# A change to a kernel

A Trainium2 kernel in raw Bass. Each change is traced through the code before it is run; then its result is given, and at the end why.

## The inputs

From the reference program:

~~~python
D_MODEL = 2048
BATCH = 1
SEQ = 256
DEPTH = 2
GRID_W = 64
CTX_LEN = 256
HEAD_DIM = 128
A_Q_HEADS = 8
A_KV_HEADS = 2
B_Q_HEADS = 8
B_KV_HEADS = 2
WINDOW = 128
ATTN_BLOCK = 128
ROPE_THETA = 10000.0
AXIS_DIM = HEAD_DIM // 2
Q_WIDTH = (A_Q_HEADS + B_Q_HEADS) * HEAD_DIM
KV_WIDTH = (A_KV_HEADS + B_KV_HEADS) * HEAD_DIM
ATTN_IN_WIDTH = Q_WIDTH + 2 * KV_WIDTH
HYENA_ORDER = 2
HYENA_IN_WIDTH = (HYENA_ORDER + 1) * D_MODEL
SHORT_CONV = 3
FILTER_EMB = 33
FILTER_HIDDEN = 64
DECAY_TARGET = 1e-2
FAST_DECAY_PCT = 0.3
SLOW_DECAY_PCT = 1.5
MAX_DECAY = math.log(DECAY_TARGET) / FAST_DECAY_PCT
MIN_DECAY = math.log(DECAY_TARGET) / SLOW_DECAY_PCT
D_FF = 4 * D_MODEL
N_MOD = 6
N_ATTN_LAYERS = (DEPTH + 1) // 2
N_HYENA_LAYERS = DEPTH // 2
EPS = 1e-6
kernel_name = 'hybrid_swa_axial_hyena_dit_block'
_drawn_inputs = setup_inputs
def setup_inputs(seed: int = 0) -> dict:
    key = jax.random.key(seed)
    ks = iter(jax.random.split(key, 40))
    def nrm(shape, scale):
        return scale * jax.random.normal(next(ks), shape, jnp.float32)
    D = D_MODEL
    NA = N_ATTN_LAYERS
    NH = N_HYENA_LAYERS
    return {
        'x': nrm((BATCH, SEQ, D), 1.0),
        'c': nrm((BATCH, D), 1.0),
        'ctx': nrm((BATCH, CTX_LEN, D), 1.0),
        'c_ctx': nrm((D,), 1.0),
        'mod_w': nrm((DEPTH, D, N_MOD * D), 0.5 * D ** -0.5),
        'mod_b': nrm((DEPTH, N_MOD * D), 0.01),
        'norm_mix_g': 1.0 + nrm((DEPTH, D), 0.02),
        'norm_mlp_g': 1.0 + nrm((DEPTH, D), 0.02),
        'attn_w_in': nrm((NA, D, ATTN_IN_WIDTH), D ** -0.5),
        'attn_w_out': nrm((NA, Q_WIDTH, D), Q_WIDTH ** -0.5),
        'attn_sink': nrm((NA, A_Q_HEADS), 1.0),
        'attn_q_norm': 1.0 + nrm((NA, HEAD_DIM), 0.02),
        'attn_k_norm': 1.0 + nrm((NA, HEAD_DIM), 0.02),
        'hy_w_in': nrm((NH, D, HYENA_IN_WIDTH), D ** -0.5),
        'hy_b_in': nrm((NH, HYENA_IN_WIDTH), 0.01),
        'hy_conv_w': nrm((NH, SHORT_CONV, HYENA_IN_WIDTH), SHORT_CONV ** -0.5),
        'hy_conv_b': nrm((NH, HYENA_IN_WIDTH), 0.01),
        'hy_f_w1': nrm((NH, FILTER_EMB, FILTER_HIDDEN), FILTER_EMB ** -0.5),
        'hy_f_b1': nrm((NH, FILTER_HIDDEN), 0.1),
        'hy_f_freq1': 1.0 + nrm((NH, FILTER_HIDDEN), 0.02),
        'hy_f_w2': nrm((NH, FILTER_HIDDEN, FILTER_HIDDEN), FILTER_HIDDEN ** -0.5),
        'hy_f_b2': nrm((NH, FILTER_HIDDEN), 0.1),
        'hy_f_freq2': 1.0 + nrm((NH, FILTER_HIDDEN), 0.02),
        'hy_f_w3': nrm((NH, FILTER_HIDDEN, HYENA_ORDER * D), FILTER_HIDDEN ** -0.5),
        'hy_skip': nrm((NH, HYENA_ORDER, D), 0.5),
        'hy_w_out': nrm((NH, D, D), D ** -0.5),
        'hy_b_out': nrm((NH, D), 0.01),
        'mlp_w1': nrm((DEPTH, D, D_FF), D ** -0.5),
        'mlp_w2': nrm((DEPTH, D_FF, D), D_FF ** -0.5),
        'final_g': 1.0 + nrm((D,), 0.02),
    }
def setup_inputs(seed=0):
    import zlib
    import numpy as np
    out = dict(_drawn_inputs(seed))
    spreads = {}
    factors = {'norm_mix_g': 2.884,
     'norm_mlp_g': 4.523,
     'attn_sink': 64.0,
     'attn_q_norm': 8.0,
     'attn_k_norm': 8.0,
     'hy_b_in': 12.164,
     'hy_conv_b': 12.977,
     'hy_f_freq1': 4.704,
     'hy_f_freq2': 5.087,
     'hy_b_out': 200.0,
     'final_g': 24.79}
    for name, (base, spread) in spreads.items():
        noise = np.random.default_rng([zlib.crc32(name.encode()), seed]).standard_normal(out[name].shape)
        drawn = base * np.exp(spread * noise) if base else spread * noise
        out[name] = jnp.asarray(drawn.astype(out[name].dtype))
    for name, factor in factors.items():
        out[name] = (out[name] * factor).astype(out[name].dtype)
    return out
~~~

## The kernel

This version passes the check below. Parts that the changes do not touch are left out, as marked.

~~~python
import math
from contextlib import ExitStack
import numpy as np
import concourse.bass as bass
from concourse import mybir
P = 128
D = 2048
TOK = 256
KB = D // P
D_FF = 4 * D
GRID_W = 64
HEAD = 128
THETA = 10000.0
WINDOW = 128
EPS = 1e-6
QSCALE = HEAD ** -0.5
HEADS = 16
A_HEADS = 8
# ... lines 19 to 25 left out
NFREQ = 256
N_MOD = 6
UNIT_KB = 4
# ... lines 29 to 35 stand in the diff
ACT = mybir.ActivationFunctionType
ALU = mybir.AluOpType
AX = mybir.AxisListType
ds = bass.ds
# ... lines 40 to 47 left out
IDENT, SWAP, N_CONST = 0, P, 2 * P
COS, SIN, MASK, N_ROPE = 0, TOK, 2 * TOK, 3 * TOK
def constants():
    f32 = np.float32
    ident = np.eye(P, dtype=f32)
# ... lines 53 to 70 left out
    fwd = np.concatenate([np.cos(th), -np.sin(th)], 1).reshape(2, P, 2 * NFREQ).transpose(1, 0, 2)
    n = np.arange(TOK)[None] + TOK // 2
    ph = np.pi * (np.arange(NFREQ)[:, None] + 0.5) * n / TOK
    back = np.concatenate([np.cos(ph), -np.sin(ph)], 0) / TOK
    back = back.reshape(4, P, TOK).transpose(1, 0, 2)
# ... lines 76 to 84 left out
def build(nc, a):
    stack = ExitStack()
    def sem(name):
        return stack.enter_context(nc.semaphore(name))
    def sb(name, shape, dt=F32, scope=None):
        return (scope or stack).enter_context(nc.sbuf_tensor(name, shape, dt))
    with stack:
# ... lines 92 to 94 left out
        mod = sb("mod", [P, 2 * N_MOD * KB])
        mod_ctx = sb("mod_ctx", [P, 2 * KB])
        silu = sb("silu", [P, 2 * KB])
# ... lines 98 to 110 stand in the diff
        w_hi = sb("w_hi", [P, RING, UNIT_KB, UNIT_COLS], F32R)
        w_lo = sb("w_lo", [P, RING, UNIT_KB, UNIT_COLS], F32R)
        slab = sb("slab", [P, RING, SLAB])
        acc = sb("acc", [P, 2, SLAB])
        lo_sum = sb("lo_sum", [P, 2, 2, TOK])
        sum_sb = sb("sum_sb", [P, 2, 2, TOK])
        with ExitStack() as early:
            s = early
            hid_a, hid_k, hid_1 = (sb(n, [HID, TOK], scope=s) for n in ("hid_a", "hid_k", "hid_1"))
            hid_2 = sb("hid_2", [HID, TOK], scope=s)
            f_w = sb("f_w", [HID, 2 * HID + 4], scope=s)
            feats = sb("feats", [FILTER_EMB, TOK], scope=s)
# ... lines 123 to 132 stand in the diff
            probs = sb("probs", [P, 2, 512], scope=s)
            probs_t = sb("probs_t", [P, 2, 4, TOK], scope=s)
            q_rot = sb("q_rot", [P, 2, TOK], scope=s)
            q_sin = sb("q_sin", [P, 2, TOK], scope=s)
            k_sq = sb("k_sq", [P, 4, TOK], scope=s)
            sm = sb("sm", [P, 2, 4], scope=s)
            v = sb("v", [P, KV_HEADS, 4, HEAD], scope=s)
        lat = sb("lat", [P, KB, 2 * TOK], F32R)
        alt = sb("alt", [P, KB, 2 * TOK], F32R)
        with ExitStack() as s:
# ... lines 143 to 148 stand in the diff
            vt = sb("vt", [P, KV_HEADS, 2 * TOK], scope=s)
            rope = sb("rope", [P, N_ROPE], scope=s)
            cos_q, cos_k = sb("cos_q", [P, TOK], scope=s), sb("cos_k", [P, TOK], scope=s)
            swap_q, swap_k = sb("swap_q", [P, P], scope=s), sb("swap_k", [P, P], scope=s)
        with ExitStack() as s:
# ... lines 154 to 157 left out
            fwd = sb("fwd", [P, 2, 2 * NFREQ], scope=s)
            back = sb("back", [P, 4, TOK], scope=s)
        ps = stack.enter_context(nc.psum_tensor("ps", [P, 8, 512], F32))
        spec_dram = nc.dram_tensor("spec_dram", (8, P, 4, 512), F32, kind="Internal").ap()
        ident = const[:, IDENT:IDENT + P]
# ... lines 163 to 165 left out
        def vec(name, i=0, n=1):
            return vecs[:, ds(VECS[name] + i, n)]
        in_const, in_vecs, in_x, in_ctx = sem("in_const"), sem("in_vecs"), sem("in_x"), sem("in_ctx")
        in_fw, in_w1, in_feats, in_fwd0 = sem("in_fw"), sem("in_w1"), sem("in_feats"), sem("in_fwd0")
        in_rope = sem("in_rope")
        in_fwd, in_back = sem("in_fwd"), sem("in_back")
        in_w3 = [sem("in_w3_0"), sem("in_w3_1")]
        in_decay = [sem("in_decay_0"), sem("in_decay_1")]
        unit_landed = [sem(f"unit_landed{j}") for j in range(RING)]
        slab_landed = [sem(f"slab_landed{j}") for j in range(RING)]
        hi_ready, split_ready = sem("hi_ready"), sem("split_ready")
        units_done = sem("units_done")
# ... lines 178 to 198 stand in the diff
            "k_swapped", "k_v", "k_squared", "kq_sums", "k_spread"))
        q_swapped, q_v = sem("q_swapped"), sem("q_v")
        scores, scored_v, row_max, exp_done, prob_v, probs_turned, probs_copied = (sem(n) for n in (
            "scores", "scored_v", "row_max", "exp_done", "prob_v", "probs_turned", "probs_copied"))
        scored_w = sem("scored_w")
        head_out, head_hi, head_ready = sem("head_out"), sem("head_hi"), sem("head_ready")
        h_landed = sem("h_landed")
        turned, tok_ready, z_spec, spec_v, y_back = (sem(n) for n in (
# ... lines 207 to 209 left out
        T_Q, T_KV, T_OUT, T_MLP0 = 1, 5, 7, 11
# ... lines 211 to 214 left out
        M_KV, M_ATT = M_Q + 8, M_Q + 12
# ... lines 216 to 220 left out
        FIN_Q, FIN_KV, FIN_ATT, FIN_OUT, FIN_MLP0 = 1, 2, 3, 4, 5
        FIN_HY = FIN_MLP0 + 8
        FIN_HOUT = FIN_HY + 4
        half = SLAB // P
# ... lines 225 to 250 left out
        def pe_iter(e, T, tile, ready, ctx_tile=None):
            for n in range(8):
# ... lines 253 to 258 left out
                for kk in range(UNIT_KB):
                    kb = (n % 4) * UNIT_KB + kk
                    for fb in range(2):
                        cols = slice(fb * P, (fb + 1) * P)
                        for t, bank in ((tile, 2 * g + fb), (ctx_tile, 4 + 2 * g + fb)):
# ... lines 264 to 267 left out
                            mm = e.matmul(ps[:, bank, 0:TOK], w_lo[:, n % RING, kk, cols], t[:, kb, 0:TOK],
                                          start=False, stop=(kb == KB - 1))
                mm.then_inc(units_done, 1)
        def pe_finish(e, sl_count, fin, n_acc):
            e.wait_ge(slabs_used, 4 * sl_count + 4)
# ... lines 273 to 280 stand in the diff
            e.wait_ge(units_done, 8 * T + n - 3)
# ... lines 282 to 286 left out
        def dve_slabs(e, sl, i, j0, n):
            for slot, m4, kb, ac, _, first in sl.each(i, j0, n):
                e.wait_ge(slab_landed[slot], 16 * (m4 + 1))
                scale = silu[:, ds(kb, 1)]
                if first:
                    e.tensor_scalar(acc[:, ac], slab[:, slot], scale, None, ALU.mult).then_inc(slabs_used, 1)
                else:
                    e.wait_ge(slabs_used, 4 * m4 + slot + 5 - len(sl.halves))
                    e.scalar_tensor_tensor(acc[:, ac], slab[:, slot], scale, acc[:, ac],
# ... lines 296 to 304 stand in the diff
            def bank(self, g, part):
# ... lines 306 to 326 left out
        class KeysValues(Readout):
            def __init__(self, dst):
                self.dst = dst
            def ctx_bank(self, g, part):
                return ps[:, 4 + 2 * g:6 + 2 * g, part * TOK:(part + 1) * TOK]
            def act_head(self, e, T, g):
                self.act_wait(e, T, g)
                e.activation(lo_sum[:, g], self.bank(g, 1), ACT.Copy)
                e.activation(sum_sb[:, g], self.ctx_bank(g, 1), ACT.Copy).then_inc(lo_copied, 1)
            def dve_head(self, e, T, g):
                e.wait_ge(lo_copied, 2 * T + g + 1)
                d = self.dst[:, 2 * g:2 * g + 2, :]
                e.tensor_tensor(d[:, :, 0:TOK], self.bank(g, 0), lo_sum[:, g], ALU.add)
                e.tensor_tensor(d[:, :, TOK:2 * TOK], self.ctx_bank(g, 0), sum_sb[:, g],
                                ALU.add).then_inc(psum_free, 1)
# ... lines 342 to 427 left out
        def dve_iter(e, T, prev, cur, i, sl, finish=None):
            for n in range(8):
                dve_split(e, T, n)
                if n == 0 and prev:
                    prev.dve_tail(e, T - 1, 0)
                if n == 3:
                    if finish:
                        dve_finish(e, *finish)
                    if prev:
                        prev.dve_head(e, T - 1, 1)
                if n == 4 and prev:
                    prev.dve_tail(e, T - 1, 1)
                if n >= 4 and sl:
                    r = sl.per // 4
                    dve_slabs(e, sl, i, (n - 4) * r, r)
                if n == 7:
                    cur.dve_head(e, T, 0)
# ... lines 445 to 458 left out
        def act_stats(e, k, src, *waits):
            for w in waits:
                e.wait_ge(*w)
            for c in range(4):
                if 4 * k + c >= 2:
                    e.wait_ge(square_sums, 4 * k + c - 1)
                e.activation(sq[:, c % 2], src[:, 4 * c:4 * c + 4, :], ACT.Square).then_inc(squares, 1)
        def pe_stats(e, k):
# ... lines 467 to 481 stand in the diff
            e.wait_ge(rs_root, r + 1)
            e.tensor_tensor(Tm, Y, Y, ALU.mult).then_inc(rs_v, 1)
            e.wait_ge(rs_v, 6 * r + 3)
            e.tensor_tensor(Tm, Tm, A, ALU.mult).then_inc(rs_v, 1)
            e.wait_ge(rs_v, 6 * r + 4)
# ... lines 487 to 508 stand in the diff
                kb = 4 * c + kk
                if shift_ap is None:
                    ins = e.tensor_scalar(h[:, kk], h[:, kk], gains_ap[:, kb:kb + 1], None, ALU.mult)
                else:
                    ins = e.tensor_scalar(h[:, kk], h[:, kk], gains_ap[:, kb:kb + 1], shift_ap[:, kb:kb + 1],
                                          ALU.mult, ALU.add)
            ins.then_inc(normed, 1)
# ... lines 516 to 537 left out
        SL_KV = Slabs(0, [6], 8, M_KV)
# ... lines 539 to 547 left out
        def mod_col(layer, half_):
            return layer * N_MOD * KB + half_ * HB
# ... lines 550 to 554 left out
        def _(e):
# ... lines 556 to 561 left out
            with e.Fori(0, 2) as cc:
                for par in range(2):
                    c = 2 * cc + par
                    for j in range(16):
# ... lines 566 to 574 left out
                        if j in (4, 7):
                            name, dst, signal = (("x", x, in_x), ("ctx", xc, in_ctx))[j // 7]
                            e.dma_start(dst[:, ds(4 * c, 4), :], a[name][:, ds(4 * c, 4), :]).then_inc(signal, 16)
            sp_call(e, T_Q, 4, a["attn_w_in"], 0, 0, SL_Q)
            e.wait_ge(norm_ready, 8)
# ... lines 580 to 584 left out
            def mlp(layer, T, q_, sl_up, sl_down):
                sp_call(e, T, 4, a[f"mlp_w1_{layer}"], 0, q_ * D, sl_up)
                sp_call(e, T + 4, 4, a[f"mlp_w2_{layer}"], q_ * D, 0, sl_down)
# ... lines 588 to 596 stand in the diff
                    sp_iter(e, T_HY + 3 * c + k, a["hy_w_in"], 0, (c + part * 4) * 512, k, sl_hy(c))
                sp_slabs(e, sl_hy(c), 3, 0, 4)
                for o in range(2):
                    e.wait_ge(spec_v, 6 * (2 * c + o) + 6)
                    e.dma_start(h_spec[:], spec_dram[ds(2 * c + o, 1)].rearrange("a p f c -> (a p) f c")
# ... lines 602 to 606 left out
            for c in range(4):
                e.wait_ge(normed, 8 * 5 + 2 * c + 2)
                e.dma_start(a["y"][:, 4 * c:4 * c + 4, :], hm[:, c % 2]).then_inc(stored, 16)
                if c == 1:
                    e.wait_ge(stored, 2 * 16)
                    e.sem_inc(out_v, 1)
            e.wait_ge(stored, 4 * 16)
        @block.tensor
        def _(e):
# ... lines 616 to 622 stand in the diff
            e.wait_ge(in_feats, 16)
# ... lines 624 to 627 left out
            e.wait_ge(silu_v, 3)
            e.wait_ge(in_fwd0, 16)
            e.wait_ge(in_const, 16)
            def pe_slab(c, r):
                j = PE_SLABS[r]
                e.wait_ge(slab_landed[j % RING], 16 * (4 * c + j // RING + 1))
                pair = silu[:].rearrange("p (w k) -> p w k", w=2)[:, :, j]
                for b in range(2):
                    mm = e.matmul(ps[0:2, 4 + b, :], pair, slab[:, j % RING, b * 512:(b + 1) * 512],
                                  start=(r == 0), stop=(r == len(PE_SLABS) - 1))
                mm.then_inc(slab_free[j % RING], 1)
            with e.Fori(0, 2) as cc:
# ... lines 640 to 645 stand in the diff
                        e.wait_ge(taps_ready, 2 * c + o + 4)
                        for tb in range(2):
                            mm = e.matmul(ps[:, tb, :], hid_2[:, tb * P:(tb + 1) * P], w3[:, par, o, :],
                                          start=True, stop=True)
# ... lines 650 to 695 stand in the diff
                mm.then_inc(vt_turned, 1)
            for pr in range(2):
                e.wait_ge(tables, 5)
                for h in range(2):
                    mm = e.matmul(ps[:, 4 + pr, h * TOK:(h + 1) * TOK], swap_k[:] if pr else swap,
                                  kt[:, 2 * pr + h, 0:TOK], start=True, stop=True)
                mm.then_inc(k_swapped, 1)
            for h in range(2):
                for c in range(4):
                    e.wait_ge(k_squared, h + 1)
                    tb = (h * 4 + c) % 8
                    mm = e.matmul(ps[:, 6, tb:tb + 1], k_sq[:, 2 * h + c // 2, (c % 2) * P:(c % 2 + 1) * P],
# ... lines 708 to 727 left out
            def pe_heads(kv, n, pair):
# ... lines 729 to 736 left out
                def turn(j):
                    e.wait_ge(prob_v, 4 * n + j + 1)
                    e.wait_ge(probs_copied, 4 * n + j + 1)
                    for kc in range(4):
                        mm = e.transpose(ps[:, 3 + j % 2, kc * P:(kc + 1) * P], probs[:, j % 2, kc * P:(kc + 1) * P], ident)
                    mm.then_inc(probs_turned, 1)
                def values(h):
                    e.wait_ge(probs_copied, 4 * n + 2 * h + 2 + 2)
                    e.wait_ge(head_ready, 2 * n + h + 1)
                    for kc in range(4):
                        mm = e.matmul(ps[:, 5 + h, 0:TOK], v[:, kv, kc, :], probs_t[:, h, kc, :],
# ... lines 748 to 758 left out
                values(1)
# ... lines 760 to 765 stand in the diff
            pe_finish(e, M_MLP0, FIN_OUT, 2)
            def mlp_q(layer, q_):
                T = (T_MLP0, T_MLP1)[layer] + 8 * q_
                h0 = 32 * layer + 8 * q_
                with e.Fori(0, 4) as i:
                    pe_iter(e, T + i, lat, lambda j: (norm_ready, (9, 17)[layer] + j))
                if layer == 0:
                    pe_finish(e, M_MLP0 + 8 * q_ + 4, FIN_MLP0 + 2 * q_, 1)
                with e.Fori(0, 4) as i:
# ... lines 775 to 786 stand in the diff
                for o in range(2):
# ... lines 788 to 792 left out
                    for tb in range(2):
                        for fb in range(4):
                            mm = e.transpose(ps[:, tb, fb * P:(fb + 1) * P], u[:, 0, fb, tb * P:(tb + 1) * P], ident)
                    mm.then_inc(turned, 1)
# ... lines 797 to 802 stand in the diff
                                          start=(kb == 0), stop=(kb == 1))
                    mm.then_inc(z_spec, 1)
                    e.wait_ge(spec_v, 6 * s_ + 6 + 6)
                    if o == 0:
                        e.wait_ge(in_back, 16)
                    for fb in range(4):
                        for f in range(4):
                            mm = e.matmul(ps[:, fb // 2, (fb % 2) * TOK:(fb % 2 + 1) * TOK],
                                          y_spec[:, f, fb * P:(fb + 1) * P], back[:, f, :],
                                          start=(f == 0), stop=(f == 3))
                    mm.then_inc(y_back, 1)
                pe_finish(e, M_HY + 4 * c + 4, FIN_HY + c, 1)
                e.wait_ge(conv_v, 6 * c + 6)
            with e.Fori(0, 4) as i:
# ... lines 817 to 827 stand in the diff
            e.sem_inc(lo_copied, 2)
            e.sem_inc(spec_copied, 2)
            e.sem_inc(exp_done, 2)
            e.sem_inc(probs_copied, 2)
            e.wait_ge(in_vecs, 16)
            e.activation(silu_e[:], vec("c", 0, 2 * KB), ACT.Exp, scale=-1.0).then_inc(silu_exp, 1)
            e.wait_ge(hid_v, 7)
            e.activation(hid_1[:], hid_a[:], ACT.Sin).then_inc(hid_sin, 1)
            e.wait_ge(hid_v, 14)
# ... lines 837 to 859 stand in the diff
            act_norm(e, 1, alt)
            r = act_call(e, T_Q, 4, None, Queries)
            act_iter(e, T_KV, r, KeysValues(kt))
            act_iter(e, T_KV + 1, KeysValues(kt), KeysValues(vt))
            act_flush(e, T_KV + 1, KeysValues(vt))
            for h in range(2):
                e.wait_ge(psum_free, 2 * (T_KV + 2))
                e.activation(k_sq[:, 2 * h:2 * h + 2, :].rearrange("p a t -> p (a t)"), kt[:, 2 + h, :],
                             ACT.Square).then_inc(k_squared, 1)
# ... lines 869 to 922 left out
                act_flush(e, T + 31, Gated((G2, G4)[layer], 3, (OUT_M0, OUT_M1)[layer] + 24))
# ... lines 924 to 935 stand in the diff
                    cur = ShortConv(k, part * KB + 4 * c, 6 * c + 2 * k)
# ... lines 937 to 944 left out
                e.activation(alt[:, ds(4 * c, 4), 0:TOK], u[:, 0], ACT.Copy).then_inc(z_hi, 1)
            e.wait_ge(gains, 4)
# ... lines 947 to 957 stand in the diff
            e.sem_inc(psum_free, 2)
            e.sem_inc(slabs_used, 4)
            for j in range(RING):
# ... lines 961 to 967 stand in the diff
            e.sem_inc(head_ready, 2)
            e.sem_inc(head_out, 2)
            e.sem_inc(spec_v, 6)
            e.memset(ones[:], 1.0).then_inc(started, 1)
            e.wait_ge(silu_exp, 1)
            e.tensor_scalar(silu_e[:], silu_e[:], 1.0, None, ALU.add).then_inc(silu_v, 1)
            e.wait_ge(silu_v, 1)
            e.reciprocal(silu[:], silu_e[:]).then_inc(silu_v, 1)
            e.wait_ge(silu_v, 2)
            e.tensor_tensor(silu[:], silu[:], vec("c", 0, 2 * KB), ALU.mult).then_inc(silu_v, 1)
            def hidden_arg(n, b, fr):
# ... lines 979 to 986 left out
                for m, part in enumerate(parts):
                    e.wait_ge(hid_v, 7 * n + 3 + m)
                    e.scalar_tensor_tensor(hid_a[:], hid_k[:], -part, hid_a[:], ALU.mult, ALU.add).then_inc(hid_v, 1)
# ... lines 990 to 995 left out
            with e.Fori(0, 2) as cc:
# ... lines 997 to 1003 stand in the diff
                            o = r // 6
                            e.wait_ge(taps_mm, 2 * c + o + 5)
                            e.wait_ge(in_decay[par], 16 * (cc + 1))
                            e.tensor_tensor(taps[:, o], ps[:, 0:2, :], decay[:, par], ALU.mult).then_inc(taps_ready, 1)
                        e.wait_ge(slab_landed[j % RING], 16 * (4 * c + j // RING + 1))
                        s_ = slab[:, j % RING]
                        if r == 0:
                            e.tensor_scalar(sums[:, 0], s_, silu[:, 0:1], None, ALU.mult).then_inc(acc_ready, 1)
                            e.tensor_scalar(sums[:, 1], s_, silu[:, KB:KB + 1], None,
                                            ALU.mult).then_inc(slab_free[j % RING], 1)
                        else:
                            before = mine[r - 1]
                            e.wait_ge(acc_ready, len(mine) * c + r)
                            e.scalar_tensor_tensor(sums[:, 0], s_, silu[:, j:j + 1], sums[:, 0],
                                                   ALU.mult, ALU.add).then_inc(acc_ready, 1)
# ... lines 1019 to 1044 stand in the diff
            e.wait_ge(in_const, 16)
            qn, kn = vec("q_norm"), vec("k_norm")
# ... lines 1047 to 1050 left out
            e.tensor_scalar(neg_sink[:], vec("sink", 0, A_HEADS), -1.0, None, ALU.mult).then_inc(tables, 1)
# ... lines 1052 to 1141 left out
                    dve_heads(kv, 2 * kv + pair, pair)
            r = dve_call(e, T_OUT, 4, None, lambda i: Gated(G1, i, OUT_0), SL_OUT,
# ... lines 1144 to 1150 stand in the diff
            def mlp(layer, q_, prev, sl_up, sl_down, fin_before, fin_mid):
                T = (T_MLP0, T_MLP1)[layer] + 8 * q_
# ... lines 1153 to 1155 left out
            mlp(0, 0, None, SL_UP0, sl_mlp0(0, 1), None, (FIN_MLP0, [mod_col(0, 11)]))
            with e.Fori(1, w_ff) as q_:
                mlp(0, q_, Gated(G2, 3, OUT_M0 + 8 * (q_ - 1)), sl_mlp0(q_, 0), sl_mlp0(q_, 1),
# ... lines 1159 to 1165 stand in the diff
            dve_norm(e, 3, x, gain[:, 0:KB], mods(1, 0), lat)
            with e.Fori(0, 4) as c:
# ... lines 1168 to 1175 left out
                for o in range(2):
# ... lines 1177 to 1191 left out
                    for fb in range(4):
                        ins = e.tensor_scalar(z[:, fb], z[:, fb], vec("skip", o * KB + 4 * c + fb), None, ALU.mult)
# ... lines 1194 to 1196 left out
                    for fb in range(4):
                        ins = e.scalar_tensor_tensor(z[:, fb], ps[:, fb // 2, (fb % 2) * TOK:(fb % 2 + 1) * TOK],
                                                     rs_filter[:, ds(o * KB + 4 * c + fb, 1)], z[:, fb],
                                                     ALU.mult, ALU.add)
                    ins.then_inc(conv_v, 1)
# ... lines 1202 to 1204 left out
                e.tensor_tensor(alt[:, ds(4 * c, 4), TOK:2 * TOK], z, alt[:, ds(4 * c, 4), 0:TOK].bitcast(F32),
                                ALU.subtract).then_inc(z_ready, 1)
                dve_finish(e, FIN_HY + c, [mod_col(1, 7 + c)])
# ... lines 1208 to 1214 stand in the diff
            mlp(1, 0, None, None, None, None, None)
# ... lines 1216 to 1222 stand in the diff
                dve_normalise(e, 5, x, vec("final_g", 0, KB), None, c)
# ... lines 1224 to 1256 left out
~~~

## The check

Each version is built for the chip and then run in the instruction-level simulator with its race detector on. The run must end, and the outputs must be finite and agree with the reference within bounds. A version can fail by a data race, a semaphore race, a deadlock, NaN or inf, wrong values, a read of memory that it has not written, or a refusal by the build. The simulator fills memory that was never written with NaN and refuses most reads of bytes that still belong to an earlier tile.

## Change 1, to the kernel above

~~~diff
--- before.py
+++ after.py
@@ -29,7 +29,7 @@
 UNIT_COLS = 256
 SLAB = 1024
 RING = 4
-PE_SLABS = (1, 4, 7, 9, 12, 14)
+PE_SLABS = (1, 4, 7, 10, 12)
 MAGIC = 1.5 * 2.0 ** 23
 F32 = mybir.dt.float32
 F32R = mybir.dt.float32r
@@ -98,13 +98,12 @@
         silu_e = sb("silu_e", [P, 2 * KB])
         gain = sb("gain", [P, 2 * KB])
         gate_bias = sb("gate_bias", [P, KB])
-        ones = sb("ones", [P, 2])
+        ones = sb("ones", [P, P])
+        mod_part = sb("mod_part", [P, 2, SLAB // P])
         neg_sink = sb("neg_sink", [P, A_HEADS])
         rs_a, rs_r = sb("rs_a", [P, 32]), sb("rs_r", [P, 32])
         rs_y, rs_t = sb("rs_y", [P, 32]), sb("rs_t", [P, 32])
-        rs_lat = sb("rs_lat", [P, 4])
-        rs_ctx = rs_lat[:, 2:4]
-        stat_sums = sb("stat_sums", [P, 4])
+        tap_sums = sb("tap_sums", [P, 2 * KB])
         rs_k, rs_q = sb("rs_k", [P, 8]), sb("rs_q", [P, 16])
         rs_filter = sb("rs_filter", [P, 32])
         raw = sb("raw", [P, RING, UNIT_KB, UNIT_COLS])
@@ -123,10 +122,11 @@
             w3 = sb("w3", [HID, 2, 2, 512], scope=s)
             decay = sb("decay", [P, 2, 2, 512], scope=s)
             taps = sb("taps", [P, 2, 2, 512], scope=s)
-            taps_sq = sb("taps_sq", [P, 2, 512], scope=s)
+            start_part = sb("start_part", [P, 2, 4 * SLAB // P], scope=s)
             spec = sb("spec", [P, 4, 512], scope=s)
             acc_odd = sb("acc_odd", [P, 2, SLAB], scope=s)
             rows = sb("rows", [2, SLAB], scope=s)
+            sum_sq = sb("sum_sq", [P, 4, 2 * TOK], scope=s)
             fwd0 = sb("fwd0", [P, 2, 2 * NFREQ], scope=s)
         with ExitStack() as mid:
             s = mid
@@ -143,6 +143,9 @@
             sq = sb("sq", [P, 2, 4, TOK], scope=s)
             hm = sb("hm", [P, 2, 4, TOK], scope=s)
             xc = sb("xc", [P, KB, TOK], scope=s)
+            rs_tok = sb("rs_tok", [P, 2 * TOK], scope=s)
+            rn = [sb(n, [P, 2 * TOK], scope=s) for n in ("rn_a", "rn_r", "rn_y")]
+            rn.append(rn[1])
         with ExitStack() as s:
             q = sb("q", [P, HEADS, TOK], scope=s)
             kt = sb("kt", [P, KV_HEADS, 2 * TOK], scope=s)
@@ -178,21 +181,20 @@
         lo_copied, psum_free = sem("lo_copied"), sem("psum_free")
         slabs_used, acc_ready = sem("slabs_used"), sem("acc_ready")
         slab_free = [sem(f"slab_free{j}") for j in range(RING)]
-        rows_copied, start_cols = sem("rows_copied"), sem("start_cols")
-        mod_cols, mod_ready = sem("mod_cols"), sem("mod_ready")
+        rows_copied, start_turned, start_summed = sem("rows_copied"), sem("start_turned"), sem("start_summed")
+        sq_summed = sem("sq_summed")
+        mod_cols, mod_ready, mod_summed = sem("mod_cols"), sem("mod_ready"), sem("mod_summed")
         started = sem("started")
         silu_exp, silu_v = sem("silu_exp"), sem("silu_v")
         tables = sem("tables")
         squares, square_sums = sem("squares"), sem("square_sums")
         rs_v, rs_root = sem("rs_v"), sem("rs_root")
-        rs_spread = sem("rs_spread")
         gains, normed, norm_hi, norm_ready = sem("gains"), sem("normed"), sem("norm_hi"), sem("norm_ready")
         x_hi_added = sem("x_hi_added")
         squared, hidden_hi, hidden_ready = sem("squared"), sem("hidden_hi"), sem("hidden_ready")
         centred, tapped = sem("centred"), sem("tapped")
         hid_mm, hid_v, hid_sin = sem("hid_mm"), sem("hid_v"), sem("hid_sin")
-        taps_mm, taps_ready, taps_squared = sem("taps_mm"), sem("taps_ready"), sem("taps_squared")
-        taps_summed = sem("taps_summed")
+        taps_mm, taps_ready = sem("taps_mm"), sem("taps_ready")
         spec_mm, spec_copied, spec_stored = sem("spec_mm"), sem("spec_copied"), sem("spec_stored")
         vt_turned, v_ready = sem("vt_turned"), sem("v_ready")
         k_swapped, k_v, k_squared, kq_sums, k_spread = (sem(n) for n in (
@@ -273,8 +275,8 @@
             e.wait_ge(mod_ready, fin + 1)
             for h in range(n_acc):
                 for b in range(half):
-                    mm = e.matmul(ps[:, 7, h * half + b:h * half + b + 1], acc[:, h, b * P:(b + 1) * P], ones[:, 0:1],
-                                  start=True, stop=True)
+                    mm = e.transpose(ps[:, 4 + 2 * h + b // 4, (b % 4) * P:(b % 4 + 1) * P],
+                                     acc[:, h, b * P:(b + 1) * P], ident)
             mm.then_inc(mod_cols, 1)
         def act_split(e, T, n):
             e.wait_ge(unit_landed[n % RING], 16 * (2 * T + n // 4 - 1))
@@ -296,9 +298,13 @@
                                            ALU.mult, ALU.add).then_inc(slabs_used, 1)
         def dve_finish(e, fin, dests):
             e.wait_ge(mod_cols, fin + 1)
+            for h in range(len(dests)):
+                ins = e.tensor_reduce(mod_part[:, h], ps[:, 4 + 2 * h:6 + 2 * h, :].rearrange("p a (b k) -> p (a b) k", k=P),
+                                      AX.X, ALU.add)
+            ins.then_inc(mod_summed, 1)
+            e.wait_ge(mod_summed, fin + 1)
             for h, at in enumerate(dests):
-                ins = e.tensor_tensor(mod[:, ds(at, half)], ps[:, 7, h * half:(h + 1) * half],
-                                      vec("mod_b", at, half), ALU.add)
+                ins = e.tensor_tensor(mod[:, ds(at, half)], mod_part[:, h], vec("mod_b", at, half), ALU.add)
             ins.then_inc(mod_ready, 1)
             e.wait_ge(mod_ready, fin + 2)
         class Readout:
@@ -467,15 +473,13 @@
             for c in range(4):
                 e.wait_ge(squares, 4 * k + c + 1)
                 for kk in range(4):
-                    for tb in range(2):
-                        mm = e.matmul(ps[:, 6, tb:tb + 1], sq[:, c % 2, kk, tb * P:(tb + 1) * P], ones[:, 0:1],
-                                      start=(c == 0 and kk == 0 and tb == 0), stop=(c == 3 and kk == 3 and tb == 1),
-                                      skip_group_check=True)
+                    mm = e.matmul(ps[:, 6, 0:TOK], ones[:], sq[:, c % 2, kk, :],
+                                  start=(c == 0 and kk == 0), stop=(c == 3 and kk == 3))
                 mm.then_inc(square_sums, 1)
-        def dve_rsqrt(e, r, sums, n, scale, eps, out, *waits):
+        def dve_rsqrt(e, r, sums, n, scale, eps, out, *waits, temps=(rs_a, rs_r, rs_y, rs_t)):
             for w in waits:
                 e.wait_ge(*w)
-            A, R, Y, Tm = rs_a[:, 0:n], rs_r[:, 0:n], rs_y[:, 0:n], rs_t[:, 0:n]
+            A, R, Y, Tm = (t[:, 0:n] for t in temps)
             e.tensor_scalar(A, sums, scale, eps, ALU.mult, ALU.add).then_inc(rs_v, 1)
             e.wait_ge(rs_v, 6 * r + 1)
             e.reciprocal(R, A).then_inc(rs_v, 1)
@@ -487,22 +491,15 @@
             e.tensor_scalar(Tm, Tm, -0.5, 1.5, ALU.mult, ALU.add).then_inc(rs_v, 1)
             e.wait_ge(rs_v, 6 * r + 5)
             e.tensor_tensor(out, Y, Tm, ALU.mult).then_inc(rs_v, 1)
-        def act_root(e, r, n):
+        def act_root(e, r, n, temps=(rs_a, rs_r, rs_y, rs_t)):
             e.wait_ge(rs_v, 6 * r + 2)
-            e.activation(rs_y[:, 0:n], rs_r[:, 0:n], ACT.Sqrt).then_inc(rs_root, 1)
-        def pe_spread(e, k, r, rs):
-            e.wait_ge(rs_v, 6 * r + 6)
-            if k:
-                e.wait_ge(normed, 8 * k)
-            for tb in range(2):
-                mm = e.matmul(ps[:, 5, tb * P:(tb + 1) * P], rs[:, tb:tb + 1].to_broadcast([P, P]), ident,
-                              start=True, stop=True)
-            mm.then_inc(rs_spread, 1)
+            e.activation(temps[2][:, 0:n], temps[1][:, 0:n], ACT.Sqrt).then_inc(rs_root, 1)
+        def factors(k):
+            at = TOK * (k == 1)
+            return rs_tok[:, at:at + TOK].rearrange("p (a t) -> p a t", a=1).to_broadcast([P, 4, TOK])
         def dve_normalise(e, k, src, gains_ap, shift_ap, c):
-            if c == 0:
-                e.wait_ge(rs_spread, k + 1)
             h = hm[:, c % 2]
-            e.tensor_tensor(h, src[:, 4 * c:4 * c + 4, :], ps[:, 5:6, 0:TOK].to_broadcast([P, 4, TOK]),
+            e.tensor_tensor(h, src[:, 4 * c:4 * c + 4, :], factors(k),
                             ALU.mult).then_inc(normed, 1)
             e.wait_ge(normed, 8 * k + 2 * c + 1)
             for kk in range(4):
@@ -588,9 +585,6 @@
             mlp(0, T_MLP0, 0, SL_UP0, sl_mlp0(0, 1))
             with e.Fori(1, w_ff) as q_:
                 mlp(0, T_MLP0 + 8 * q_, q_, sl_mlp0(q_, 0), sl_mlp0(q_, 1))
-            e.wait_ge(head_ready, 2 + HEADS)
-            e.dma_start(fwd[:], a["fwd"]).then_inc(in_fwd, 16)
-            e.dma_start(back[:], a["back"]).then_inc(in_back, 16)
             e.wait_ge(spec_stored, 9 * 16)
             with e.Fori(0, 4) as c:
                 for k, part in enumerate((2, 0, 1)):
@@ -616,7 +610,6 @@
             e.sem_inc(units_done, 8)
             e.sem_inc(taps_mm, 4)
             e.sem_inc(scores, 1)
-            e.sem_inc(start_cols, 2)
             e.sem_inc(mod_cols, 1)
             e.wait_ge(started, 1)
             e.wait_ge(in_fw, 16)
@@ -640,6 +633,8 @@
                 for par in range(2):
                     c = 2 * cc + par
                     for o in range(2):
+                        if o == 0:
+                            e.wait_ge(start_summed, c + 1)
                         pe_slab(c, 3 * o)
                         if o == 0:
                             e.wait_ge(in_w3[par], 16 * (cc + 1))
@@ -650,46 +645,42 @@
                         mm.then_inc(taps_mm, 1)
                         pe_slab(c, 3 * o + 1)
                         e.wait_ge(taps_ready, 2 * c + o + 5)
+                        e.wait_ge(spec_copied, 4 * (2 * c + o) + 2)
+                        for b in range(4):
+                            for tb in range(2):
+                                e.transpose(ps[:, 6 + b // 2, (b % 2) * TOK + tb * P:(b % 2) * TOK + (tb + 1) * P],
+                                            taps[:, o, tb, b * P:(b + 1) * P], ident)
                         for f in range(4):
                             e.wait_ge(spec_copied, 4 * (2 * c + o) + f + 1)
                             for kb in range(2):
                                 mm = e.matmul(ps[:, 2 + f % 2, :], fwd0[:, kb, f * P:(f + 1) * P], taps[:, o, kb, :],
                                               start=(kb == 0), stop=(kb == 1))
                             mm.then_inc(spec_mm, 1)
-                        pe_slab(c, 3 * o + 2)
-                        if o == 1:
-                            for k in range(2):
-                                e.wait_ge(squares, 2 * c + k + 1)
-                                for tb in range(2):
-                                    for kk in range(4):
-                                        mm = e.matmul(ps[:, 6, ds(32 + 4 * c + 2 * k + tb, 1)],
-                                                      sq[:, k, kk, tb * P:(tb + 1) * P], ones[:, 0:1],
-                                                      start=(kk == 0), stop=(kk == 3))
-                                mm.then_inc(square_sums, 1)
-                        e.wait_ge(taps_squared, 2 * c + o + 1)
-                        for b in range(4):
-                            for tb in range(2):
-                                mm = e.matmul(ps[:, 6, ds(o * KB + 4 * c + b, 1)], taps_sq[:, tb, b * P:(b + 1) * P],
-                                              ones[:, 0:1], start=(tb == 0), stop=(tb == 1))
-                        mm.then_inc(taps_summed, 1)
+                        if o == 0:
+                            pe_slab(c, 2)
                     e.wait_ge(rows_copied, c + 1)
                     e.wait_ge(slab_free[3], 4 * c + 5)
-                    at = (acc, acc_odd)[par]
+                    for w in range(2):
+                        for b in range(half):
+                            e.transpose(ps[:, 4 + 2 * w + b // 4, (b % 4) * P:(b % 4 + 1) * P],
+                                        (acc, acc_odd)[par][:, w, b * P:(b + 1) * P], ident)
                     for b in range(half):
-                        for w in range(2):
-                            col = ps[:, 7, ds(2 * half * c + 2 * b + w, 1)]
-                            e.matmul(col, at[:, w, b * P:(b + 1) * P], ones[:, 0:1], start=True, stop=False)
-                            mm = e.matmul(col, rows[:, b * P:(b + 1) * P], ident[0:2, w:w + 1], start=False, stop=True)
-                    mm.then_inc(start_cols, 1)
-            pe_spread(e, 0, 0, rs_lat)
-            pe_spread(e, 1, 0, rs_ctx)
+                        mm = e.transpose(ps[:, 0, 2 * b:2 * b + 2], rows[:, b * P:(b + 1) * P], ident[0:2, 0:2])
+                    mm.then_inc(start_turned, 1)
+            e.wait_ge(sq_summed, 10)
+            for c in range(4):
+                mm = e.matmul(ps[:, 1, :], ones[:], sum_sq[:, c, :], start=(c == 0), stop=(c == 3))
+            mm.then_inc(square_sums, 8)
+            e.wait_ge(start_summed, 5)
             with e.Fori(0, 4) as i:
                 pe_iter(e, T_Q + i, lat, lambda j: (norm_ready, 1 + j))
             pe_finish(e, M_KV, FIN_Q, 2)
+            e.wait_ge(mod_ready, FIN_Q + 2)
             with e.Fori(0, 2) as i:
                 pe_iter(e, T_KV + i, lat, lambda j: (norm_ready, 5 + j), alt)
             e.wait_ge(psum_free, 2 * (T_KV + 2))
             pe_finish(e, M_ATT, FIN_KV, 1)
+            e.wait_ge(mod_ready, FIN_KV + 2)
             for h in range(KV_HEADS):
                 for tb in range(4):
                     mm = e.transpose(ps[:, h, tb * P:(tb + 1) * P], vt[:, h, tb * P:(tb + 1) * P], ident)
@@ -760,6 +751,7 @@
             for kv in range(KV_HEADS):
                 with e.Fori(0, 2) as pair:
                     pe_heads(kv, 2 * kv + pair, pair)
+            e.wait_ge(head_ready, 2 + HEADS)
             pe_finish(e, M_OUT, FIN_ATT, 2)
             with e.Fori(0, 4) as i:
                 pe_iter(e, T_OUT + i, alt, lambda j: (head_ready, 2 + HEADS))
@@ -775,12 +767,11 @@
                     pe_iter(e, T + 4 + i, alt, lambda j: (hidden_ready, h0 + 2 * j + 2))
                 if layer == 0:
                     pe_finish(e, M_MLP0 + 8 * q_ + 8, FIN_MLP0 + 2 * q_ + 1, 1)
+            e.wait_ge(mod_ready, FIN_OUT + 2)
             pe_stats(e, 2)
-            pe_spread(e, 2, 4, rs_lat)
             with e.Fori(0, w_ff) as q_:
                 mlp_q(0, q_)
             pe_stats(e, 3)
-            pe_spread(e, 3, 5, rs_lat)
             with e.Fori(0, 4) as c:
                 for k in range(3):
                     pe_iter(e, T_HY + 3 * c + k, lat, lambda j: (norm_ready, 13 + j))
@@ -797,6 +788,7 @@
                     e.wait_ge(tok_ready, s_ + 1)
                     if o == 0:
                         e.wait_ge(in_fwd, 16)
+                    e.wait_ge(mod_ready, FIN_HY + c + 1)
                     for f in range(4):
                         for kb in range(2):
                             mm = e.matmul(ps[:, 2 + f, :], fwd[:, kb, f * P:(f + 1) * P], z_tok[:, kb, :],
@@ -817,11 +809,9 @@
                 pe_iter(e, T_HOUT + i, alt, lambda j: (z_ready, 4))
             pe_finish(e, M_END, FIN_HOUT, 1)
             pe_stats(e, 4)
-            pe_spread(e, 4, 6, rs_lat)
             with e.Fori(0, w_ff) as q_:
                 mlp_q(1, q_)
             pe_stats(e, 5)
-            pe_spread(e, 5, 7, rs_lat)
         @block.scalar
         def _(e):
             e.sem_inc(hi_ready, 8)
@@ -837,23 +827,25 @@
             e.activation(hid_2[:], hid_a[:], ACT.Sin).then_inc(hid_sin, 1)
             with e.Fori(0, 4) as c:
                 for o in range(2):
-                    e.wait_ge(taps_ready, 2 * c + o + 5)
-                    e.wait_ge(taps_summed, 2 * c + o + 1)
-                    e.activation(taps_sq[:], taps[:, o], ACT.Square).then_inc(taps_squared, 1)
                     e.wait_ge(spec_stored, 16 * (2 * c + o + 1))
                     for f in range(4):
                         e.wait_ge(spec_mm, 4 * (2 * c + o) + f + 1)
                         e.activation(spec[:, f], ps[:, 2 + f % 2, :], ACT.Copy).then_inc(spec_copied, 1)
+                        if f == 0:
+                            for b in range(4):
+                                turned_taps = ps[:, 6 + b // 2, (b % 2) * TOK:(b % 2 + 1) * TOK]
+                                e.activation(turned_taps, turned_taps, ACT.Square,
+                                             accum_out=tap_sums[:, ds(o * KB + 4 * c + b, 1)])
                     e.wait_ge(spec_copied, 4 * (2 * c + o) + 4 + 2)
                     e.dma_start(spec_dram[ds(2 * c + o, 1)].rearrange("a p f c -> (a p) f c"), spec[:]
                                 ).then_inc(spec_stored, 16)
                     if o == 0:
+                        e.wait_ge(sq_summed, 2 * c + 2)
                         for k, (src, landed) in enumerate(((x, in_x), (xc, in_ctx))):
                             e.wait_ge(landed, 16 * (c + 1))
                             e.activation(sq[:, k], src[:, ds(4 * c, 4), :], ACT.Square).then_inc(squares, 1)
-                e.wait_ge(taps_summed, 2 * c + 3)
                 e.activation(rows[:].rearrange("w (b n) -> w b n", b=2), ps[0:2, 4:6, :], ACT.Copy).then_inc(rows_copied, 1)
-            act_root(e, 0, 4)
+            act_root(e, 0, 2 * TOK, rn)
             act_root(e, 1, 32)
             e.wait_ge(spec_stored, 9 * 16)
             act_norm(e, 0, lat)
@@ -924,12 +916,15 @@
             r = act_call(e, T_OUT, 4, None, lambda i: Gated(G1, i, OUT_0))
             act_flush(e, T_OUT + 3, r)
             act_stats(e, 2, x, (psum_free, 2 * T_MLP0))
-            act_root(e, 4, 2)
+            act_root(e, 4, TOK, rn)
             act_norm(e, 2, lat)
             mlps(0)
             act_stats(e, 3, x, (psum_free, 2 * T_HY))
-            act_root(e, 5, 2)
+            act_root(e, 5, TOK, rn)
             act_norm(e, 3, lat)
+            e.wait_ge(norm_ready, 16)
+            e.dma_start(fwd[:], a["fwd"]).then_inc(in_fwd, 16)
+            e.dma_start(back[:], a["back"]).then_inc(in_back, 16)
             with e.Fori(0, 4) as c:
                 prev = None
                 for k, part in enumerate((2, 0, 1)):
@@ -947,11 +942,11 @@
             r = act_call(e, T_HOUT, 4, None, lambda i: Gated(G3, i, OUT_H, bias=True))
             act_flush(e, T_HOUT + 3, r)
             act_stats(e, 4, x, (psum_free, 2 * T_MLP1))
-            act_root(e, 6, 2)
+            act_root(e, 6, TOK, rn)
             act_norm(e, 4, lat)
             mlps(1)
             act_stats(e, 5, x, (psum_free, 2 * (T_MLP1 + 32)))
-            act_root(e, 7, 2)
+            act_root(e, 7, TOK, rn)
         @block.vector
         def _(e):
             e.sem_inc(split_ready, 8)
@@ -961,7 +956,8 @@
                 e.sem_inc(slab_free[j], 1)
             e.sem_inc(mod_ready, 1)
             e.sem_inc(taps_ready, 4)
-            e.sem_inc(taps_summed, 1)
+            e.sem_inc(sq_summed, 2)
+            e.sem_inc(start_summed, 1)
             e.sem_inc(spec_stored, 16)
             e.sem_inc(q_v, 3)
             e.sem_inc(probs_turned, 2)
@@ -997,7 +993,6 @@
                 for par in range(2):
                     c = 2 * cc + par
                     sums = (acc, acc_odd)[par]
-                    e.wait_ge(start_cols, c + 1)
                     mine = [j for j in range(16) if j not in PE_SLABS]
                     for r, j in enumerate(mine):
                         if r in (1, 6):
@@ -1019,26 +1014,34 @@
                             e.wait_ge(slab_free[before % RING], 4 * c + before // RING + 2)
                             e.scalar_tensor_tensor(sums[:, 1], s_, silu[:, KB + j:KB + j + 1], sums[:, 1],
                                                    ALU.mult, ALU.add).then_inc(slab_free[j % RING], 1)
+                    for k in range(2):
+                        e.wait_ge(squares, 2 * c + k + 1)
+                        e.tensor_reduce(sum_sq[:, ds(c, 1), k * TOK:(k + 1) * TOK].rearrange("p a t -> p (a t)"),
+                                        sq[:, k].rearrange("p k t -> p t k"), AX.X, ALU.add).then_inc(sq_summed, 1)
+                    e.wait_ge(start_turned, c + 1)
+                    for w in range(2):
+                        ins = e.tensor_reduce(mod_part[:, w], ps[:, 4 + 2 * w:6 + 2 * w, :].rearrange(
+                            "p a (b k) -> p (a b) k", k=P), AX.X, ALU.add)
+                    ins.then_inc(silu_v, 1)
+                    e.wait_ge(silu_v, 4 + c)
+                    e.tensor_tensor(start_part[:, :, ds(half * c, half)], mod_part[:],
+                                    ps[:, 0, 0:2 * half].rearrange("p (b w) -> p w b", w=2), ALU.add).then_inc(start_summed, 1)
             e.sem_inc(slabs_used, 4 * M_Q)
-            e.wait_ge(square_sums, 8)
-            e.wait_ge(taps_summed, 9)
-            e.tensor_reduce(stat_sums[:], ps[:, 6, 32:48].rearrange("p (c k) -> p k c", c=4), AX.X,
-                            ALU.add).then_inc(silu_v, 1)
-            e.wait_ge(silu_v, 4)
-            dve_rsqrt(e, 0, stat_sums[:], 4, 1.0 / D, EPS, rs_lat[:])
-            e.wait_ge(start_cols, 6)
+            e.wait_ge(start_summed, 5)
             for w, dst in enumerate((mod, mod_ctx)):
-                ins = e.tensor_tensor(dst[:, 0:2 * KB], ps[:, 7, 0:4 * KB].rearrange("p (n w) -> p n w", w=2)[:, :, w],
-                                      vec("mod_b", 0, 2 * KB), ALU.add)
+                ins = e.tensor_tensor(dst[:, 0:2 * KB], start_part[:, w], vec("mod_b", 0, 2 * KB), ALU.add)
             ins.then_inc(mod_ready, 1)
-            dve_rsqrt(e, 1, ps[:, 6, 0:32], 32, 1.0, EPS, rs_filter[:], (taps_summed, 9))
+            e.sem_inc(mod_summed, 1)
+            dve_rsqrt(e, 0, ps[:, 1, :], 2 * TOK, 1.0 / D, EPS, rs_tok[:], (square_sums, 8), temps=rn)
+            dve_rsqrt(e, 1, tap_sums[:], 32, 1.0, EPS, rs_filter[:], (rows_copied, 4))
             e.wait_ge(mod_ready, 2)
             dve_gain(e, 1, gain[:, 0:KB], mods(0, 1), vec("mix_g", 0, KB))
             dve_norm(e, 0, x, gain[:, 0:KB], mods(0, 0), lat)
             dve_gain(e, 2, gain[:, KB:2 * KB], mod_ctx[:, KB:2 * KB], vec("mix_g", 0, KB))
             dve_norm(e, 1, xc, gain[:, KB:2 * KB], mod_ctx[:, 0:KB], alt)
             r = dve_call(e, T_Q, 4, None, Queries, SL_Q)
-            dve_iter(e, T_KV, r, KeysValues(kt), 0, SL_KV, (FIN_Q, [mod_col(0, 4), mod_col(0, 5)]))
+            dve_finish(e, FIN_Q, [mod_col(0, 4), mod_col(0, 5)])
+            dve_iter(e, T_KV, r, KeysValues(kt), 0, SL_KV)
             dve_iter(e, T_KV + 1, KeysValues(kt), KeysValues(vt), 1, SL_KV)
             dve_flush(e, T_KV + 1, KeysValues(vt))
             e.wait_ge(in_rope, 16)
@@ -1144,7 +1147,7 @@
                          (FIN_ATT, [mod_col(0, 8), mod_col(0, 9)]))
             dve_flush(e, T_OUT + 3, r)
             dve_finish(e, FIN_OUT, [mod_col(0, 7), mod_col(0, 10)])
-            dve_rsqrt(e, 4, ps[:, 6, 0:2], 2, 1.0 / D, EPS, rs_lat[:, 0:2], (square_sums, 12))
+            dve_rsqrt(e, 4, ps[:, 6, 0:TOK], TOK, 1.0 / D, EPS, rs_tok[:, 0:TOK], (square_sums, 12), temps=rn)
             e.wait_ge(mod_ready, FIN_OUT + 2)
             dve_gain(e, 3, gain[:, 0:KB], mods(0, 4), vec("mlp_g", 0, KB))
             dve_norm(e, 2, x, gain[:, 0:KB], mods(0, 3), lat)
@@ -1159,7 +1162,7 @@
                     (FIN_MLP0 + 2 * q_ - 1, [mod_col(1, 2 * q_ - 2)]), (FIN_MLP0 + 2 * q_, [mod_col(1, 2 * q_ - 1)]))
             dve_flush(e, T_MLP0 + 31, Gated(G2, 3, OUT_M0 + 24))
             dve_finish(e, FIN_MLP0 + 7, [mod_col(1, 6)])
-            dve_rsqrt(e, 5, ps[:, 6, 0:2], 2, 1.0 / D, EPS, rs_lat[:, 0:2], (square_sums, 16))
+            dve_rsqrt(e, 5, ps[:, 6, 0:TOK], TOK, 1.0 / D, EPS, rs_tok[:, 0:TOK], (square_sums, 16), temps=rn)
             e.wait_ge(mod_ready, FIN_HY + 1)
             e.tensor_tensor(gate_bias[:], mods(1, 2), vec("b_out", 0, KB), ALU.mult)
             dve_gain(e, 4, gain[:, 0:KB], mods(1, 1), vec("mix_g", KB, KB))
@@ -1208,7 +1211,7 @@
             r = dve_call(e, T_HOUT, 4, None, lambda i: Gated(G3, i, OUT_H), SL_HOUT)
             dve_flush(e, T_HOUT + 3, r)
             dve_finish(e, FIN_HOUT, [mod_col(1, 11)])
-            dve_rsqrt(e, 6, ps[:, 6, 0:2], 2, 1.0 / D, EPS, rs_lat[:, 0:2], (square_sums, 20))
+            dve_rsqrt(e, 6, ps[:, 6, 0:TOK], TOK, 1.0 / D, EPS, rs_tok[:, 0:TOK], (square_sums, 20), temps=rn)
             e.wait_ge(mod_ready, FIN_HOUT + 2)
             dve_gain(e, 5, gain[:, 0:KB], mods(1, 4), vec("mlp_g", KB, KB))
             dve_norm(e, 4, x, gain[:, 0:KB], mods(1, 3), lat)
@@ -1216,7 +1219,7 @@
             with e.Fori(1, w_ff) as q_:
                 mlp(1, q_, Gated(G4, 3, OUT_M1 + 8 * (q_ - 1)), None, None, None, None)
             dve_flush(e, T_MLP1 + 31, Gated(G4, 3, OUT_M1 + 24))
-            dve_rsqrt(e, 7, ps[:, 6, 0:2], 2, 1.0 / D, EPS, rs_lat[:, 0:2], (square_sums, 24))
+            dve_rsqrt(e, 7, ps[:, 6, 0:TOK], TOK, 1.0 / D, EPS, rs_tok[:, 0:TOK], (square_sums, 24), temps=rn)
             for c in range(4):
                 if c == 2:
                     e.wait_ge(out_v, 1)
~~~

### Trace

1. The diff, hunk by hunk.
 - `PE_SLABS` drops from six to five entries.
 - `ones` grows to [P, P]; `mod_part`, `tap_sums` are new; `rs_lat`, `stat_sums` go.
 - Early scope: `taps_sq` goes, `start_part` and `sum_sq` arrive. Another scope gains `rs_tok` and three `rn` tiles.
 - Semaphores: `start_cols`, `rs_spread`, `taps_squared`, `taps_summed` go; `start_turned`, `start_summed`, `sq_summed`, `mod_summed` arrive.
 - `pe_finish` transposes `acc` into banks 4 to 7; `dve_finish` reduces them into `mod_part`.
 - `pe_stats` uses an all-ones stationary tile into bank 6; `dve_rsqrt`/`act_root` take `temps`; `pe_spread` goes; `dve_normalise` reads `rs_tok`.
 - SP loses the fwd/back loads; ACT gains them.
 - The opening loop on PE, ACT and DVE is rewritten; PE gains waits on `mod_ready` and others.

2. Slab split. `PE_SLABS = (1, 4, 7, 10, 12)`; `mine` = 0,2,3,5,6,8,9,11,13,14,15, eleven entries. PE calls: o=0 gives r=0, 1, 2; o=1 gives `pe_slab(c, 3)` and `pe_slab(c, 4)`. All five are covered, and `stop` falls on r=4. Ring slots of the PE slabs: 1, 0, 3, 2, 0. DVE takes slots 0,2,3,1,2,0,1,3,1,2,3. Each slot totals four per c: slot 0 has 0,4,8,12; slot 1 has 1,5,9,13; slot 2 has 2,6,10,14; slot 3 has 3,7,11,15. `acc_ready` rises once per `mine` entry, `len(mine) * c + r` adapts. Does `before` still hold? It waits on `slab_free[before % RING]` reaching 4c+before//RING+2, with one initial increment: index j gives count 4c+j//4+1, plus 1 initial. It matches.

3. Order in a slot between engines. Slot 0: j=0 DVE, 4 PE, 8 DVE, 12 PE. Slot 1: 1 PE, then 5, 9, 13 DVE. SP refills a slot only after it is freed (those lines are left out), so counts stay monotone. PE's end-of-c wait `slab_free[3] >= 4c+5` is j=15, the last DVE slab, so both sums are complete there: each earlier sum step is awaited through `acc_ready` and `before`.

4. Possible cycle in the opening loop. PE slab 7 in `pe_slab(c, 2)` comes after the o=0 spectra. These need `taps_ready`, which DVE gives at r=1 (j=2) and r=6 (j=9). For o=0: PE does slab 1, taps matmul, slab 4, then waits for `taps_ready` 2c+5, made by DVE at r=1 before slab 2. Slab 4 needs slot 0 freed by j=0, done at r=0. For o=1: `pe_slab(c, 3)` is slab 10, in slot 2, which needs j=6 freed by DVE (r=4). Taps matmul o=1 follows slab 10, and DVE at r=6 (j=9) waits for `taps_mm` 2c+6. SP issues in order: slab 10's load needs slot 2 freed by j=6; slab 8 needs j=4 free; 9 needs j=5. All precede r=6. Slab 11 needs slot 3 freed by 7, PE o=0, done earlier. Slab 12 needs 8 freed, r=5. No cycle.

5. PSUM in that loop. Taps matmul writes banks 0, 1; taps read by DVE; spectra banks 2, 3; the row sums 4, 5 partitions 0–1; taps transposes 6, 7. Start transposes write 4 to 7 and `ps[:, 0, ...]` after `rows_copied >= c+1`. ACT's squares of banks 6, 7 precede the row copy in ACT's queue; in-order queue, and `rows_copied` fires on its later completion. Squares themselves carry no increment: `e.activation(turned_taps, turned_taps, ACT.Square, accum_out=...)`. Is PE writing 6–7 at o=1 ordered after o=0's squares? PE waits `spec_copied >= 4(2c+o)+2`. With the initial 2, this is all of the copies up to 4(2c+o), i.e. f=3 of the previous order, after the squares in ACT's strict FIFO. At c=0, o=0 the value 2 comes from the seed. ACT reads 6–7 after `spec_mm` f=0 which follows the transposes on PE. Closed.

6. Bank 0 at the next c. PE waits `start_summed >= c+1` before `pe_slab`, seeded 1, so DVE has read banks 0 and 4–7 of c−1 before PE rewrites 4, 5. The taps matmul to bank 0 comes later still. Before the start transposes into bank 0, taps o=1 was read by DVE (awaited by `taps_ready`). `rows` is rewritten by ACT at c+1 after PE's transposes? The row copy of c+1 follows ACT's `spec_mm` waits of c+1, which PE issues after those transposes. `mod_part` rewritten at c+1 after `start_part`'s read on DVE: `start_turned >= c+2` implies PE passed `start_summed >= c+2`. Closed.

7. `acc` reuse: DVE no longer waits `start_cols`; at c+2 it rewrites the same parity. DVE itself waited `start_turned >= c+1` before leaving c. Closed. `sq` rewrite: ACT waits `sq_summed >= 2c+2`, seed 2, both reductions of c−1. Closed. `slab` first op at c+1 unaffected.

8. ACT row copy formerly waited on `taps_summed`, which ordered it after the r=5 row matmuls. Now its only wait is removed: `e.wait_ge(taps_summed, 2 * c + 3)` has gone. ACT reads `ps[0:2, 4:6, :]`, last written by slab 12 in `pe_slab(c, 4)`. What precedes? For o=1 PE order: slab 10, taps, slab 12, transposes, spectra, and ACT waited `spec_mm` 4(2c+1)+4 before it. Matmuls complete in program order, so slab 12 is done. Closed. `rows_copied` reaches 4 on DVE, covering `tap_sums`, by ACT's FIFO: the last squares precede the row copy.

9. After the loop. `sq_summed >= 10` = 2+8; PE then writes bank 1 from `ones` and `sum_sq`. Bank 1's last reader is DVE's taps multiply, ordered. fp32 N=512 fits one bank. `mm.then_inc(square_sums, 8)`: `square_sums` then matches k=2's counts (12 = 8+4). An increment of 8 on a compute instruction: the main page of the Trainium skill says compute semaphores increment by 1, while the passing code's `sem_inc` seeds differ in kind. The Bass rules say "Can increment by 1". The Trainium skill does not say a larger one is refused on a matmul.

10. `start_summed >= 5` on PE, then T_Q writes banks 0–3. Bank 1 is still read by `dve_rsqrt(0)`; T_Q waits `norm_ready >= 1`, after `rs_tok`. Seed `mod_summed` 1, with FIN_Q=1: `mod_summed >= fin+1` = 2 after the first finish. Matches, provided each later fin finishes in increasing order, as `mod_ready` already requires.

11. `pe_finish` banks 4–7 against users. FIN_Q: T_KV uses ctx banks 4–7, and PE waits `mod_ready >= FIN_Q+2` first; DVE finishes before `dve_iter`. It counts 3: seed 1, start 1, FIN_Q 1. FIN_KV writes 4–5 after `psum_free >= 2(T_KV+2)`; is the last KV tail read done? Seed 2 plus two per iteration gives exactly that. FIN_ATT (n_acc 2) follows `head_ready >= 2+HEADS`; banks 3–6 of heads have been read by then. FIN_OUT writes 4–7; `pe_stats` into 6 waits `mod_ready >= FIN_OUT+2`.

12. MLP finishes use banks 4–5 only (n_acc 1). Stats bank 6 is read by `dve_rsqrt`; next write to 6 is a later `pe_stats`. Hyena: `pe_finish` c writes banks 4, 5 after y_back into 0, 1; the next spectra write `2 + f` = 2–5 and wait `mod_ready >= FIN_HY+c+1`, meaning the previous finish. FIN_HY+0 needs 14: seed 1, starts 1, FINs 1..12 gives 14. Closed; and the readers of spectra finish before by `spec_v`. Does ACT or DVE in Hyena read 4–5 concurrently with transposes? `pe_finish` follows the `spec_v >= 6s+12` wait.

13. Hyena's finish lies before DVE's `dve_finish` at c end, while PE waits `conv_v >= 6c+6` after: no cycle.

14. fwd/back now issue on ACT after `norm_ready >= 16`. Their scope overlays others; SP formerly waited `head_ready`. With `xc`/`rs_tok` in another scope: `with ExitStack() as s` blocks close before the next, so `rs_tok`, `rn` at the tail of the sq/hm/xc block overlap q/kt/rope or fwd/back? Each `sb` with scope frees on exit, so blocks share one base. The first holds sq 8K + hm 8K + xc 16K + rs_tok 2K + rn 6K = 40 KiB. q is 16 KiB, kt 2 KV_HEADS... with KV_HEADS=4, kt 8K, vt 8K, rope 3K, then cos 2K, swaps 1K: 38 KiB. So q covers sq and hm, kt/vt cover xc, rope onward covers 32–38: `rs_tok` 32–34, rn 34–40.

15. Does `in_rope`'s load wait for `rs_tok`'s last use? The rope DMA line sits in 580–584, after `e.wait_ge(norm_ready, 8)`. norm_ready 8 follows both norms, so `rs_tok` and rn are dead by then. In the stats phases 2 on, `rs_tok` is rewritten after attention, when rope, cos and swap are dead. q/kt users end before T_OUT. Closed.

16. fwd/back block: u, z, etc. (lines 154–157 hidden) then fwd 8 KiB and back 4 KiB. If they lie over `rs_tok`/rn, loading after `norm_ready >= 16` is after k=3's last read. But k=4 rewrites `rs_tok` after Hyena, when back is dead (y_back done). That explains the move. `norm_ready` 16 covers k=3's splits, hence reads of `hm` and `rs_tok`. Closed.

17. Aliases: `rn.append(rn[1])` makes Tm = R. `Tm = Y*Y` is issued after `rs_root`, when Sqrt has read R. Sound. k=1's factor at column TOK, others 0. `rs_a` defaults still exist for r=1; r=1's `act_root` comes after r=0's. The first `hm` multiply relies on `rs_tok` without `rs_spread`: is `rs_v >= 6r+6` awaited? For k=0, r=0's final write is followed on DVE by rsqrt 1, whose own step waits `rs_v >= 6*1+1` = 7, covering it. For k=2: r=4's final increment is 30; then `mod_ready` wait, `dve_gain`, `dve_norm`. The old path waited `rs_spread`, which itself waited `rs_v`. Now `dve_normalise` has no wait at c==0. Vector DRAIN does not make a same-engine read-after-write safe per the Vector engine page of the Trainium skill. Does anything between wait on it? `dve_gain` (hidden) waits on `gains`, an increment by later DVE instructions; completion of later in-order DVE operations implies earlier ones finish, an intervening completed op. For k=2, `dve_gain(e, 3...)` sits between, and `dve_norm` needs its gains. For r=7, k=5 follows: `dve_rsqrt(e, 7, ...)`, then `for c in range(4)`: c=0, no wait, straight to `dve_normalise(e, 5, x, final_g, None, 0)`, which reads `factors(5)` = `rs_tok[:, 0:TOK]` in its first instruction. Only `if c == 2: e.wait_ge(out_v, 1)`.

18. That pair: `e.tensor_tensor(out, Y, Tm, ALU.mult).then_inc(rs_v, 1)` then `e.tensor_tensor(h, src, factors(k), ...)`, with no semaphore wait on `rs_v` 48 printed between. The kernel elsewhere waits for every same-engine dependence (`rs_v >= 6r+5` within the function). Printed lines 1219 to 1222 leave nothing between. Between r=5 and k=3 a hidden gain wait exists; for k=5 none exists.

19. Weighing: the read of `rs_tok` at k=5 follows its writer on the Vector queue unordered by any semaphore, on every schedule. The race detector is expected to report it. All other places close, so the forecast is a data race.

Verdict before the run: it fails with a data race (chance of passing: 20 in 100).

### Result

The version failed with a data race.

~~~text
RaceCondition: Single-core race (core 0)
READ(rs_tok) without proper synchronization with prior op WRITE(rs_tok) which is DVE instruction #2299, but this READ is only synchronized with DVE instructions through #2298.
Prior Instruction I-12994 : DVE TensorTensor wait:S[rs_v]>=47 out=[dt.float32@rs_tok_set:[[512, 128], [1, 256]]] in=[dt.float32@rn_y_set:[[512, 128], [1, 256]], dt.float32@rn_r_set:[[512, 128], [1, 256]]] op=AluOpType.mult  update:S[rs_v]++1
Current Instruction I-12995 : DVE TensorTensor out=[dt.float32@hm_set:[[2048, 128], [1, 1024]]] in=[dt.float32@x_set:[[4096, 128], [1, 1024]], dt.float32@rs_tok_set:[[512, 128], [0, 4], [1, 256]]] op=AluOpType.mult  update:S[normed]++1
~~~

## Trying a fix

Steps 17 and 18: I-12994 is the r=7 write of `rs_tok`, waiting for 47 and raising `rs_v` to 48; I-12995, the k=5 `hm` multiply, waits for nothing. A completion wait at the end of `dve_rsqrt` covers every call, so none relies on intervening instructions.

~~~diff
--- before.py
+++ after.py
@@ -492,4 +492,5 @@
             e.wait_ge(rs_v, 6 * r + 5)
             e.tensor_tensor(out, Y, Tm, ALU.mult).then_inc(rs_v, 1)
+            e.wait_ge(rs_v, 6 * r + 6)
         def act_root(e, r, n, temps=(rs_a, rs_r, rs_y, rs_t)):
             e.wait_ge(rs_v, 6 * r + 2)
~~~

Six increments per call bring `rs_v` to 6r+6, so the wait is met by the instruction just before it and adds no cross-engine cycle. For r=7 it is 48, the missing order. No memory is added. The left-out calls likely count r the same way, as their inner waits already need. The remaining risk is wrong values or a late fault in the final output, which the race hid. Chance of passing: 88 in 100.

The patched version passed the check.

The pass confirms that the awaited write closes the reported race and shows no second fault in the simulator; the patched version was not run on a chip. The patch cures it and keeps the whole change. It orders slightly more than the fault needs: the first step of r=1 now waits for the last write of r=0, where before only its second step did. A single wait for 48 before the final loop would also order the reported pair. That the left-out calls count r alike was a guess.

## Why change 1 failed

The deciding rule is the race detector's: on the Vector queue a read after a write of the same bytes needs a wait that covers the write, or an explicit drain, between them; the Vector engine page of the Trainium skill says that the DRAIN after every op is not a visibility fence. Before the change the order came by way of PE: `pe_spread` waited for `rs_v` >= 6r+6, and `dve_normalise` at c=0 waited for `rs_spread` >= k+1. The change deleted both.

Harm on a chip is unclear. The page measured stale data for `[P,1]` scalars and for the tail of a tile just written; this read starts at column 0 and reaches the last column only 255 elements later.

The trace in hindsight. Step 16 gives `fwd` 8 KiB, but [P, 2, 2 * NFREQ] with `NFREQ = 256` in fp32 is 1024 elements, 4 KiB per partition, the same as `back`; nothing in the verdict rests on it. Steps 17 and 18 decided the case and hold. The claims that `dve_gain` covers k=2 and k=3 rest on left-out lines, as do the rope load's place in step 15 and the hidden tiles of the scope in step 16. The patched version keeps `then_inc(square_sums, 8)`, so its pass settles step 9's doubt for the build and the simulator, not for the chip.

To carry over. When a change replaces a result handed over through another engine by a direct read on the producing Vector queue, list the semaphore waits deleted with the detour. Check for each call that a wait which covers the last write, on that write or on a later instruction of the same queue, stands before the first read, especially in the call with no instructions in between.
